# Transformer trunk: gated recurrent mixer, relative-bias attention, two feed-forward layers, norms

A Trainium2 kernel in raw Bass, and a series of changes to it. Each change is traced through the code, then its result is given.

The kernel keeps the activations `x` in SBUF and streams the weights as numbered units through six `raw` slots. The Scalar engine splits each unit into a high part `wh` and the Pool engine into a low part `wl`, in rings of three, and the Tensor engine forms each call of `product` from three float32r matmuls into PSUM banks. The Vector engine evacuates the banks, runs the convolutions, the scan, the softmax arithmetic and the residual adds, and makes the low parts of the activations; the Scalar engine makes the high parts and evaluates the table functions. Counting semaphores such as `w_hi`, `w_lo`, `w_used`, `x_acc` and `act_lo` order the engines. Within one engine, `link` makes a dependent instruction wait for the one before it.

## The inputs

The reference program's inputs, by name, type and shape:

~~~text
x: float32 [1, 512, 1024]
norm_ab: float32 [1, 1024]
w_in_ab: float32 [1, 1024, 2048]
lru_conv_w: float32 [1, 4, 512]
lru_conv_b: float32 [1, 512]
lru_gate_r_w: float32 [1, 8, 64, 64]
lru_gate_r_b: float32 [1, 512]
lru_gate_i_w: float32 [1, 8, 64, 64]
lru_gate_i_b: float32 [1, 512]
lru_lambda: float32 [1, 512]
sgu_ln_g: float32 [1, 512]
sgu_ln_b: float32 [1, 512]
sgu_w: float32 [1, 8, 128, 128]
sgu_b: float32 [1, 8, 128]
w_out_ab: float32 [1, 1024, 1024]
norm_attn: float32 [1, 1024]
w_qkv: float32 [1, 1024, 3072]
rel_bias: float32 [1, 16, 513]
w_o: float32 [1, 1024, 1024]
norm_ffn: float32 [2, 1024]
ffn_w_up: float32 [2, 1024, 5504]
ffn_conv_w: float32 [2, 3, 5504]
ffn_conv_b: float32 [2, 5504]
ffn_w_down: float32 [2, 2752, 1024]
norm_final: float32 [1024]
~~~

## The kernel

This version passes the check below. Parts that the changes do not touch are left out, as marked.

~~~python
from contextlib import ExitStack
import numpy as np
import concourse.bass as bass
from concourse import mybir
F32 = mybir.dt.float32
F32R = mybir.dt.float32r
ACT = mybir.ActivationFunctionType
ALU = mybir.AluOpType
P = 128
D = 1024
T = 512
KT = D // P
CHUNK = 64
HEADS, HD = 16, 64
PAIRS = HEADS // 2
MAX_REL = 256
D_A = 512
MT_A = D_A // P
A_CONV = 4
GROUPS = 8
D_FF = 2752
FF_PAIRS = D_FF // P
FF_TAIL = D_FF - FF_PAIRS * P
FF_KT = FF_PAIRS + 1
EPS = 1e-6
MASKED = 1e30
RAW = 6
RING = 3
UNIT = KT * P
U_AX, U_BV, U_GATES, U_BU, U_AG0, U_SGU, U_AG1 = 0, 4, 8, 9, 13, 14, 15
U_OUT = 18
U_UP = [U_OUT + KT, 0]
U_DOWN = [U_UP[0] + 2 * FF_PAIRS + 1, 0]
U_QKV = U_DOWN[0] + 3 * KT
U_WO = U_QKV + 3 * PAIRS
U_UP[1] = U_WO + KT
U_DOWN[1] = U_UP[1] + 2 * FF_PAIRS + 1
UNITS = U_DOWN[1] + 3 * KT
DOWN_KT = [8, 8, FF_KT - 16]
N_NORMS = 5
C_GAIN = 0
C_FFN = C_GAIN + N_NORMS * KT
FFN_COLS = FF_KT * 8
C_LRU = C_FFN + 2 * FFN_COLS
N_PARAMS = C_LRU + MT_A * 8
EXT = T + P
EXT_CLIP = T - MAX_REL - 1
STAT_BANK = 7
MIX_BANKS = [0, 1, 2, 5]
SIDE_BANKS = [6, 7, 3, 4]
UP_BANKS = [0, 1, 2, 5, 6, 7]
ATT_PROJ_BANKS = [0, 1]
SCORE_BANKS = [2, 3, 4]
TR_BANKS = [7, 6]
AV_BANK = 5
RES_BANKS = [[3, 4], [3, 4], [0, 1], [3, 4]]
Y_ORDER = [0, 4, 5, 6, 7, 1, 2, 3]
SCORE_GROUPS = [[(3, 0)], [(2, 0), (0, 384)], [(1, 0)]]
P_OFF = [0, 128, 384, 768]
P_COLS = 1280
TR_GROUPS = [[(0, 0), (1, 0), (2, 0), (3, 0)], [(1, 1), (2, 1), (3, 1), (3, 3)], [(2, 2), (3, 2)]]
TR_OFF = [0, 512, 1024]
KEY_OFF = [0, 512, 1024, 896]
class Steps:
    def __init__(self, sem):
        self.sem, self.n, self.turn, self.per = sem, 0, None, 0
    def enter(self, turn, per):
        self.turn, self.per, self.at = turn, per, self.n
    def leave(self, turns):
        assert self.n - self.at == self.per, (self.n - self.at, self.per)
        self.n, self.turn = self.at + turns * self.per, None
    def value(self):
        return self.n if self.turn is None else self.turn * self.per + self.n
def trunk(nc, x_in, weights, params, rel_rev, ln_g, ln_b, sgu_b, out):
    ctx = ExitStack()
    with ctx:
        def persistent(name, shape, dt):
            return ctx.enter_context(nc.sbuf_tensor(name, shape, dt))
        def sem(name):
            return ctx.enter_context(nc.semaphore(name))
        x = persistent("x", [P, KT, T], F32)
        xh = persistent("xh", [P, KT, T], F32R)
        xl = persistent("xl", [P, KT, T], F32R)
        raw = persistent("raw", [P, RAW, UNIT], F32)
        wh = persistent("wh", [P, RING, KT, P], F32R)
        wl = persistent("wl", [P, RING, KT, P], F32R)
        par = persistent("par", [P, N_PARAMS], F32)
        ident = persistent("ident", [P, P], F32)
        mean_w = persistent("mean_w", [P, P], F32R)
        rstd = persistent("rstd", [P, T], F32)
        acc = persistent("acc", [P, T], F32)
        acch = persistent("acch", [P, T], F32R)
        accl = persistent("accl", [P, T], F32R)
        sq = persistent("sq", [P, 2, T], F32)
        small = persistent("small", [P, 49], F32)
        eps = small[:, 0:1]
        idle = small[:, 1:2]
        neg_min = small[:, 2:10]
        psums = small[:, 10:18]
        lru_rate = small[:, 18:22]
        ln_mv = small[:, 22:30].rearrange("p (n c) -> p n c", c=2)
        ln_var = small[:, 30:34]
        ln_rstd = small[:, 34:38]
        ln_tmp = small[:, 38:42]
        idle2 = small[:, 42:43]
        gate_word = small[:, 43:49]
        bn6 = persistent("bn6", [P, 4, 6], F32)
        root, newt = sq[:, 0], sq[:, 1]
        with ExitStack() as phase:
            def mixer(name, shape, dt):
                return phase.enter_context(nc.sbuf_tensor(name, shape, dt))
            base_y = nc.sbuf_base
            yh = mixer("yh", [P, KT, T], F32R)
            yl = mixer("yl", [P, KT, T], F32R)
            decay = nc.alloc_sbuf_tensor_at("decay", [P, MT_A, T], F32, offset=base_y)
            expm = nc.alloc_sbuf_tensor_at("expm", [P, MT_A, T], F32, offset=base_y + KT * T * 4)
            mxh = mixer("mxh", [P, MT_A, T], F32R)
            mxl = mixer("mxl", [P, MT_A, T], F32R)
# ... lines 119 to 129 left out
        with ExitStack() as phase:
            def ffn_mem(name, shape, dt):
                return phase.enter_context(nc.sbuf_tensor(name, shape, dt))
            ah = ffn_mem("ah", [P, FF_KT, T], F32R)
            al = ffn_mem("al", [P, FF_KT, T], F32R)
            ub = [ffn_mem(f"ub{i}", [P, 2 + T], F32) for i in range(2)]
            cg = ffn_mem("cg", [P, T], F32)
            cu = ffn_mem("cu", [P, T], F32)
        with ExitStack() as phase:
            def att_mem(name, shape, dt):
                return phase.enter_context(nc.sbuf_tensor(name, shape, dt))
# ... lines 141 to 155 left out
        bank = [ctx.enter_context(nc.psum_tensor(f"bank{i}", [P, T], F32)) for i in range(8)]
        ext_d = nc.dram_tensor("ext_scratch", (HEADS, EXT), F32).ap()
        bias_d = nc.dram_tensor("bias_scratch", (HEADS, P, T), F32).ap()
# ... lines 159 to 186 left out
        def gain(norm, m):
            return par[:, bass.ds(m + (C_GAIN + norm * KT), 1)] if not isinstance(m, int) \
                else par[:, C_GAIN + norm * KT + m:C_GAIN + norm * KT + m + 1]
        def lru_par(m, k):
            return par[:, C_LRU + 8 * m + k:C_LRU + 8 * m + k + 1]
        def tile_of(buf, m):
            return buf[:, m] if isinstance(m, int) else buf[:, bass.ds(m, 1), :]
        block = ctx.enter_context(nc.Block())
        @block.sync
        def _(sp):
            def load_unit(c, turn=0):
                n = c + RAW * turn
                if c >= RAW or not isinstance(turn, int):
                    sp.wait_ge(w_lo, n - (RAW - 1))
                at = weights[n] if isinstance(n, int) else weights[bass.ds(n, 1)].rearrange("u p c -> (u p) c")
                sp.dma_start(raw[:, c % RAW, :], at).then_inc(raw_in[c % RAW], 16)
            sp.dma_start(par[:], params).then_inc(par_in, 16)
            for i in range(4):
# ... lines 205 to 240 left out
        def _(pool):
            steps = Steps(pool_step)
            def link(ins):
                ins.then_inc(pool_step, 1)
                steps.n += 1
                pool.wait_ge(pool_step, steps.value())
            def split_lo(c, turn=0):
                pool.wait_ge(w_hi, c + 1 + RAW * turn)
                nc.gpsimd.tensor_tensor(
                    wl[:, c % RING].rearrange("p k c -> p (k c)"), raw[:, c % RAW],
                    wh[:, c % RING].rearrange("p k c -> p (k c)"), ALU.subtract).then_inc(w_lo, 1)
            nc.gpsimd.memset(eps, EPS).then_inc(const_done, 1)
            nc.gpsimd.memset(idle, 0.0).then_inc(const_done, 1)
            nc.gpsimd.memset(mean_w[:].bitcast(F32), 1.0 / D).then_inc(const_done, 1)
            split_lo(0)
            split_lo(1)
            link(nc.gpsimd.memset(ident[:], 0.0))
            nc.gpsimd.affine_select(out=ident[:], in_=ident[:], compare_op=ALU.not_equal, fill=1.0, base=0,
                                    pattern=[[-1, P]], channel_multiplier=1).then_inc(ident_done, 1)
            split_lo(2)
            nc.gpsimd.memset(maskt[:], MASKED).then_inc(maskt_done, 1)
            for c in range(3, U_AG0):
                split_lo(c)
            pool.wait_ge(raw_in[U_SGU % RAW], 16 * (U_SGU // RAW + 1))
            pool.wait_ge(w_lo, U_AG0)
            nc.gpsimd.memset(raw[CHUNK:P, U_SGU % RAW].rearrange("p (g i) -> p g i", g=GROUPS)[:, :, 0:CHUNK],
                             0.0).then_inc(sgu_masked, 1)
            pool.wait_ge(sgu_masked, 1)
            split_lo(U_AG0)
            pool.wait_ge(ln_in, 16 * 4)
            for n in range(4):
                pool.wait_ge(ln_norm, n + 1)
                link(nc.gpsimd.tensor_tensor(vg[:, n], vg[:, n], lng[:], ALU.mult))
                nc.gpsimd.tensor_tensor(vg[:, n], vg[:, n], lnb[:], ALU.add).then_inc(ln_affine, 1)
            for c in range(U_SGU, 3 * RAW):
                split_lo(c)
            with pool.Fori(0, UNITS // RAW - 3) as turn:
                for c in range(3 * RAW, 4 * RAW):
                    split_lo(c, turn)
            pool.wait_ge(rstd_done, 5)
            pool.wait_ge(x_hi, 5 * KT)
            for m in range(1, KT, 2):
                nc.gpsimd.tensor_tensor(x[:, m], x[:, m], rstd[:], ALU.mult).then_inc(out_pool, 1)
        @block.scalar
        def _(act):
            def split_hi(c, turn=0):
                if c >= UNITS:
                    return
                act.wait_ge(raw_in[c % RAW], 16 * (c // RAW + 1) + 16 * turn)
                if c == U_SGU:
                    act.wait_ge(sgu_masked, 1)
                if c >= RING:
                    act.wait_ge(w_used, c - (RING - 1) + RAW * turn)
                nc.scalar.activation(wh[:, c % RING].rearrange("p k c -> p (k c)"), raw[:, c % RAW],
                                     ACT.Copy).then_inc(w_hi, 1)
            def norm_tile(norm, m, even):
                xm = tile_of(x, m)
                if norm or m >= 2:
                    act.wait_ge(x_acc, norm * KT + m - 1)
                if norm < 4:
                    nc.scalar.activation(tile_of(xh, m), xm, ACT.Copy, scale=gain(norm, m)).then_inc(x_hi, 1)
                nc.scalar.activation(tile_of(sq, even) if isinstance(m, int) else sq[:, even:even + 1, :],
                                     xm, ACT.Square).then_inc(x_sq, 1)
                if norm == 4:
                    nc.scalar.activation(xm, xm, ACT.Copy, scale=gain(norm, m)).then_inc(x_hi, 1)
            def statistics(norm):
                act.wait_ge(x_acc, (norm + 1) * KT)
                nc.scalar.activation(acch[:], acc[:], ACT.Copy).then_inc(acc_hi, 1)
                act.wait_ge(stat_mm, norm + 1)
                nc.scalar.activation(root, bank[STAT_BANK][:], ACT.Sqrt, bias=eps).then_inc(root_done, 1)
            def preload(func):
                nc.scalar.activation(idle2, idle, func)
# ... lines 313 to 323 left out
            for m in range(MT_A):
                split_hi(U_AX + m + 3)
                act.wait_ge(ax_conv, m + 1)
                nc.scalar.activation(mxh[:, m], axc[:, m], ACT.Copy).then_inc(ax_hi, 1)
            for m in range(MT_A):
# ... lines 329 to 362 left out
            def gelu_gate(m):
                act.wait_ge(mix_free, 3 * MT_A + m + 1)
                nc.scalar.activation(axp[:, 0:T], axp[:, 0:T], ACT.Gelu_apprx_tanh).then_inc(gelu_g, 1)
            def split_y(s):
                act.wait_ge(y_prod, s + 1)
                src = rec if Y_ORDER[s] < MT_A else vg
                nc.scalar.activation(yh[:, Y_ORDER[s]], src[:, Y_ORDER[s] % MT_A], ACT.Copy).then_inc(y_hi, 1)
# ... lines 370 to 379 left out
            def residual_tiles(first_unit, stage):
                for m in range(KT):
                    split_hi(first_unit + m + 3)
                    act.wait_ge(x_ready, stage * KT + m + 1)
                    norm_tile(stage + 1, m, m % 2)
                statistics(stage + 1)
            def ffn(layer):
                preload(ACT.Silu)
                base = U_UP[layer]
                def gate_up(j, turn):
                    split_hi(base + 2 * j + 3, turn)
                    act.wait_ge(conv_done[layer], 2 * j + 1 + RAW * turn)
                    nc.scalar.activation(cg[:], cg[:], ACT.Silu).then_inc(silu_done[layer], 1)
                    split_hi(base + 2 * j + 4, turn)
                    act.wait_ge(prod_done[layer], j + 1 + 3 * turn)
                    nc.scalar.activation(tile_of(ah, j + 3 * turn), cu[:] if isinstance(turn, int) else
                                         cu[:].rearrange("p (a t) -> p a t", a=1), ACT.Copy).then_inc(act_hi[layer], 1)
                with act.Fori(0, FF_PAIRS // 3) as turn:
                    for j in range(3):
                        gate_up(j, turn)
                split_hi(base + 2 * FF_PAIRS + 3)
                act.wait_ge(conv_done[layer], 2 * FF_PAIRS + 1)
                nc.scalar.activation(cg[0:FF_TAIL], cg[0:FF_TAIL], ACT.Silu).then_inc(silu_done[layer], 1)
                act.wait_ge(prod_done[layer], FF_KT)
                nc.scalar.activation(ah[0:FF_TAIL, FF_PAIRS], cu[0:FF_TAIL], ACT.Copy).then_inc(act_hi[layer], 1)
                base = U_DOWN[layer]
                stage = 1 + 2 * layer
                def down(mm, turn):
                    for u in range(3):
                        split_hi(base + 3 * mm + u + 3, turn)
                    act.wait_ge(x_ready, stage * KT + mm + 1 + 2 * turn)
                    norm_tile(stage + 1, mm + 2 * turn, mm)
# ... lines 412 to 425 left out
            def load_bias(c, turn=0):
                pair2 = 2 * c + 4 * turn
                if c >= 2:
                    act.wait_ge(score_out, 8 * (c - 1) + 16 * turn)
                src = bias_d[pair2:pair2 + 2] if isinstance(turn, int) else bias_d[bass.ds(pair2, 2)]
                act.dma_start(bias[:, c % 2], src.rearrange("h p t -> p h t")).then_inc(bias_in[c % 2], 16)
            def split_qk(c, turn, which):
                act.wait_ge(qkv_out, 3 * c + which + 1 + 6 * turn)
                nc.scalar.activation((kh if which else qh)[:, c % 2], (k_sb if which else q_sb)[:],
                                     ACT.Copy).then_inc(qk_hi, 1)
            def exponentials(c, turn, hh):
                head = 2 * c + hh
                for s, i in enumerate((3, 2, 0, 1)):
                    act.wait_ge(score_out, 4 * head + s + 1 + 16 * turn)
                    blk = p_sb[:, hh, P_OFF[i]:P_OFF[i] + P * (i + 1)]
                    nc.scalar.activation(blk, blk, ACT.Exp, scale=-1.0, bias=neg_min[:, 4 * hh + i:4 * hh + i + 1],
                                         accum_out=psums[:, 4 * hh + i:4 * hh + i + 1]).then_inc(exp_done, 1)
# ... lines 443 to 453 left out
            def split_o(c, turn, hh):
                act.wait_ge(av_mm, 2 * c + hh + 1 + 4 * turn)
                half = slice(HD * hh, HD * hh + HD)
                pair = c + 2 * turn
                dst = oh[half, pair] if isinstance(turn, int) else oh[half, bass.ds(pair, 1), :]
                src = bank[AV_BANK][half, :]
                nc.scalar.activation(dst, src if isinstance(turn, int) else src.rearrange("p (a t) -> p a t", a=1),
                                     ACT.Copy).then_inc(o_hi, 1)
# ... lines 462 to 488 left out
            split_hi(U_QKV + 5)
            attend(0, 0, True)
            attend(1, 0, True)
            with act.Fori(0, PAIRS // 2 - 2) as turn:
                attend(2, turn, True)
                attend(3, turn, True)
            attend(PAIRS - 2, 0, True)
            attend(PAIRS - 1, 0, False)
            residual_tiles(U_WO, 2)
            ffn(1)
        @block.vector
        def _(dve):
            steps = Steps(dve_step)
            def link(ins):
                ins.then_inc(dve_step, 1)
                steps.n += 1
                dve.wait_ge(dve_step, steps.value())
            stt = nc.vector.scalar_tensor_tensor
            tt = nc.vector.tensor_tensor
            ts = nc.vector.tensor_scalar
            def norm_tile(norm, m, even):
                if norm < 4:
                    dve.wait_ge(x_hi, norm * KT + m + 1)
                    stt(tile_of(xl, m), tile_of(x, m), gain(norm, m), tile_of(xh, m),
                        ALU.mult, ALU.subtract).then_inc(x_lo, 1)
                dve.wait_ge(x_sq, norm * KT + m + 1)
                if norm or m:
                    dve.wait_ge(x_acc, norm * KT + m)
                tt(acc[:], acc[:], sq[:, even], ALU.add).then_inc(x_acc, 1)
            def statistics(norm):
                dve.wait_ge(acc_hi, norm + 1)
                tt(accl[:], acc[:], acch[:], ALU.subtract).then_inc(acc_lo, 1)
                dve.wait_ge(root_done, norm + 1)
                link(nc.vector.reciprocal(rstd[:], root))
                link(tt(newt, rstd[:], rstd[:], ALU.mult))
                link(stt(newt, bank[STAT_BANK][:], EPS, newt, ALU.add, ALU.mult))
                link(ts(newt, newt, -0.5, 1.5, ALU.mult, ALU.add))
                tt(rstd[:], rstd[:], newt, ALU.mult).then_inc(rstd_done, 1)
                dve.wait_ge(rstd_done, norm + 1)
                if norm < 4:
                    link(nc.vector.memset(acc[:], 0.0))
            lam = par[:, C_LRU:C_LRU + 8 * MT_A].rearrange("p (m k) -> p m k", k=8)[:, :, 7]
            dve.wait_ge(par_in, 16)
            link(ts(ln_rstd, lam, -1.0, None, ALU.mult))
            tt(ln_var, lam, ln_rstd, ALU.max).then_inc(lam_abs, 1)
            dve.wait_ge(lam_exp, 1)
            link(ts(ln_var, ln_tmp, 2.0, None, ALU.add))
            link(nc.vector.reciprocal(ln_var, ln_var))
            link(tt(ln_tmp, ln_tmp, ln_var, ALU.mult))
            link(tt(ln_var, ln_tmp, ln_tmp, ALU.mult))
            link(ts(lru_rate, ln_var, 1.0 / 17, None, ALU.mult))
            for k in range(15, 2, -2):
                link(stt(lru_rate, lru_rate, 1.0 / k, ln_var, ALU.add, ALU.mult))
            link(stt(lru_rate, lru_rate, 1.0, ln_tmp, ALU.add, ALU.mult))
            link(ts(ln_rstd, ln_rstd, 0.0, None, ALU.max))
            link(stt(lru_rate, lru_rate, 2.0, ln_rstd, ALU.mult, ALU.add))
            link(ts(lru_rate, lru_rate, -8.0, None, ALU.mult))
            assert steps.n == LRU_STEPS, steps.n
            link(nc.vector.memset(acc[:], 0.0))
            link(nc.vector.memset(axp[:, 0:A_CONV - 1], 0.0))
            for m in range(KT):
                norm_tile(0, m, m % 2)
            dve.wait_ge(rel_in, 16)
            link(ts(ext[:, 0:EXT_CLIP], relt[:, 0:1].to_broadcast([HEADS, EXT_CLIP]), -1.0, None, ALU.mult))
            ts(ext[:, EXT_CLIP:EXT], relt[:, 0:EXT - EXT_CLIP], -1.0, None, ALU.mult).then_inc(ext_done, 1)
            statistics(0)
            def scaled_out(unit, dst):
                index = unit if unit < U_GATES else unit - 1 if unit <= U_AG0 else unit - 2
                dve.wait_ge(w_used, unit + 1)
                tt(dst, bank[MIX_BANKS[index % 4]][:], rstd[:], ALU.mult).then_inc(mix_free, 1)
                dve.wait_ge(mix_free, index + 1)
            def conv_lo(m):
                dve.wait_ge(ax_hi, m + 1)
                tt(mxl[:, m], axc[:, m], mxh[:, m], ALU.subtract).then_inc(ax_lo, 1)
            for m in range(MT_A):
                if m:
                    dve.wait_ge(ax_conv, m)
                scaled_out(U_AX + m, axp[:, A_CONV - 1:])
                link(ts(axc[:, m], axp[:, 3:3 + T], lru_par(m, 3), lru_par(m, 4), ALU.mult, ALU.add))
                link(stt(axc[:, m], axp[:, 2:2 + T], lru_par(m, 2), axc[:, m], ALU.mult, ALU.add))
                link(stt(axc[:, m], axp[:, 1:1 + T], lru_par(m, 1), axc[:, m], ALU.mult, ALU.add))
                stt(axc[:, m], axp[:, 0:T], lru_par(m, 0), axc[:, m], ALU.mult, ALU.add).then_inc(ax_conv, 1)
                if m:
                    conv_lo(m - 1)
            conv_lo(MT_A - 1)
            for m in range(MT_A):
                scaled_out(U_BV + m, vg[:, m])
            for m in range(MT_A):
                dve.wait_ge(gate_sig, 2 * m + 2)
# ... lines 578 to 582 left out
            for n in range(4):
                dve.wait_ge(tr_mm, n + 1)
                link(nc.vector.bn_stats(bn6[:, n], bank[SIDE_BANKS[n]][:]))
                link(nc.vector.bn_aggr(ln_mv[:, n], bn6[:, n]))
            ts(ln_var, ln_mv[:, :, 1], EPS, None, ALU.add).then_inc(ln_var_done, 1)
            dve.wait_ge(ln_root, 1)
            link(nc.vector.reciprocal(ln_rstd, ln_rstd))
            link(tt(ln_tmp, ln_rstd, ln_rstd, ALU.mult))
            link(tt(ln_tmp, ln_tmp, ln_var, ALU.mult))
# ... lines 592 to 596 left out
            def recurrence(m):
                dve.wait_ge(expm_root, m + 1)
                link(tt(expm[:, m], expm[:, m], axc[:, m], ALU.mult))
                link(nc.vector.tensor_tensor_scan(rec[:, m], decay[:, m], expm[:, m], 0.0, ALU.mult, ALU.add))
            def v_split_lo(n):
                dve.wait_ge(v_hi, n + 1)
                tt(mxl[:, n], vg[:, n], mxh[:, n], ALU.subtract).then_inc(v_lo, 1)
# ... lines 604 to 615 left out
            def gated(m):
                scaled_out(U_AG0 if m == 0 else U_AG1 + m - 1, axp[:, 0:T])
                dve.wait_ge(gelu_g, m + 1)
                tt(rec[:, m], rec[:, m], axp[:, 0:T], ALU.mult).then_inc(y_prod, 1)
            def y_split_lo(s):
                src = rec if Y_ORDER[s] < MT_A else vg
                dve.wait_ge(y_hi, s + 1)
                tt(yl[:, Y_ORDER[s]], src[:, Y_ORDER[s] % MT_A], yh[:, Y_ORDER[s]], ALU.subtract).then_inc(y_lo, 1)
            gated(0)
            y_split_lo(0)
            for gp in range(GROUPS // 2):
                for half in range(2):
# ... lines 628 to 633 left out
                    for g in range(2):
# ... lines 635 to 637 left out
                        if g:
                            ins.then_inc(sgu_free, 1)
                        else:
                            link(ins)
                dve.wait_ge(sgu_free, 2 * gp + 2)
# ... lines 643 to 648 left out
                gated(m)
                y_split_lo(4 + m)
            def residual_tiles(first_unit, stage):
                for m in range(KT):
                    dve.wait_ge(w_used, first_unit + m + 1)
                    tt(x[:, m], x[:, m], bank[RES_BANKS[stage][m % 2]][:], ALU.add).then_inc(x_ready, 1)
                    norm_tile(stage + 1, m, m % 2)
                statistics(stage + 1)
            def ffn(layer):
                base = U_UP[layer]
                for b in ub:
                    link(nc.vector.memset(b[:, 0:2], 0.0))
                def conv(t, turn, u, c, at):
                    dve.wait_ge(w_used, base + t + 1 + RAW * turn)
                    tt(u[:, 2:], bank[UP_BANKS[t % 6]][:], rstd[:], ALU.mult).then_inc(up_free[layer], 1)
                    dve.wait_ge(up_free[layer], t + 1 + RAW * turn)
                    tap = [par[:, bass.ds(at + k, 1)] if not isinstance(at, int) else par[:, at + k:at + k + 1]
                           for k in range(4)]
                    link(ts(c[:], u[:, 2:2 + T], tap[2], tap[3], ALU.mult, ALU.add))
                    link(stt(c[:], u[:, 1:1 + T], tap[1], c[:], ALU.mult, ALU.add))
                    stt(c[:], u[:, 0:T], tap[0], c[:], ALU.mult, ALU.add).then_inc(conv_done[layer], 1)
                cols = C_FFN + layer * FFN_COLS
                with dve.Fori(0, FF_PAIRS // 3) as turn:
                    steps.enter(turn, 12)
                    for j in range(3):
                        conv(2 * j, turn, ub[0], cg, cols + 8 * j + 24 * turn)
                        conv(2 * j + 1, turn, ub[1], cu, cols + 8 * j + 4 + 24 * turn)
                        dve.wait_ge(silu_done[layer], j + 1 + 3 * turn)
                        dve.wait_ge(conv_done[layer], 2 * j + 2 + 6 * turn)
                        tt(cu[:], cg[:], cu[:], ALU.mult).then_inc(prod_done[layer], 1)
                        dve.wait_ge(act_hi[layer], j + 1 + 3 * turn)
                        pair = j + 3 * turn
                        tt(al[:, bass.ds(pair, 1), :], cu[:].rearrange("p (a t) -> p a t", a=1),
                           ah[:, bass.ds(pair, 1), :], ALU.subtract).then_inc(act_lo[layer], 1)
                        dve.wait_ge(act_lo[layer], pair + 1)
                    steps.leave(FF_PAIRS // 3)
                conv(2 * FF_PAIRS, 0, ub[0], cg, cols + 8 * FF_PAIRS)
                dve.wait_ge(conv_done[layer], 2 * FF_PAIRS + 1)
                link(nc.vector.tensor_copy(cu[0:FF_TAIL], cg[FF_TAIL:P]))
                dve.wait_ge(silu_done[layer], FF_KT)
                tt(cu[0:FF_TAIL], cg[0:FF_TAIL], cu[0:FF_TAIL], ALU.mult).then_inc(prod_done[layer], 1)
                dve.wait_ge(act_hi[layer], FF_KT)
                tt(al[0:FF_TAIL, FF_PAIRS], cu[0:FF_TAIL], ah[0:FF_TAIL, FF_PAIRS],
                   ALU.subtract).then_inc(act_lo[layer], 1)
                stage = 1 + 2 * layer
                base_d = U_DOWN[layer]
                with dve.Fori(0, KT // 2) as turn:
                    for mm in range(2):
                        dve.wait_ge(w_used, base_d + 3 * mm + 3 + RAW * turn)
# ... lines 698 to 704 left out
            def qkv_evacuate(c, turn, which):
                dve.wait_ge(w_used, U_QKV + 3 * c + which + 1 + RAW * turn)
                ps = bank[ATT_PROJ_BANKS[(c + which) % 2]]
                if which == 0:
                    stt(q_sb[:], ps[:], -(HD ** -0.5), rstd[:], ALU.mult, ALU.mult).then_inc(qkv_out, 1)
                else:
                    tt((k_sb, v_sb)[which - 1][:], ps[:], rstd[:], ALU.mult).then_inc(qkv_out, 1)
            def qk_split_lo(c, turn, which):
                dve.wait_ge(qk_hi, 2 * c + which + 1 + 4 * turn)
                hi, lo, src = (kh, kl, k_sb) if which else (qh, ql, q_sb)
                tt(lo[:, c % 2], src[:], hi[:, c % 2], ALU.subtract).then_inc(qk_lo, 1)
            def scores(c, turn, hh):
                head = 2 * c + hh
                s = 0
                if hh == 0:
                    dve.wait_ge(bias_in[c % 2], 16 * (c // 2 + 1) + 16 * turn)
                if c >= 1 or not isinstance(turn, int):
                    dve.wait_ge(ptr_mm, 7 * (c - 1) + 3 * hh + 4 + 14 * turn)
                for g, group in enumerate(SCORE_GROUPS):
                    dve.wait_ge(score_mm, 3 * head + g + 1 + 12 * turn)
                    nc.vector.memset(gate_word[:, 3 * hh + g:3 * hh + g + 1], 0.0)
                    for i, col in group:
                        n = P * (i + 1)
                        nc.vector.tensor_tensor_reduce(
                            out=p_sb[:, hh, P_OFF[i]:P_OFF[i] + n],
                            in0=bank[SCORE_BANKS[g]][:, col:col + n], in1=bias[:, c % 2, hh, T - n:T],
                            scale=1.0, scalar=3.0e38, op0=ALU.add, op1=ALU.min,
                            accum_out=neg_min[:, 4 * hh + i:4 * hh + i + 1]).then_inc(score_out, 1)
                        s += 1
            def normalise(c, turn, hh):
                head = 2 * c + hh
                for s, i in enumerate((3, 2, 0, 1)):
                    dve.wait_ge(exp_done, 4 * head + s + 1 + 16 * turn)
                    r = psums[:, 4 * hh + i:4 * hh + i + 1]
                    nc.vector.reciprocal(r, r).then_inc(rsum_inv, 1)
                    dve.wait_ge(rsum_inv, 4 * head + s + 1 + 16 * turn)
                    blk = p_sb[:, hh, P_OFF[i]:P_OFF[i] + P * (i + 1)]
                    ts(blk, blk, r, None, ALU.mult).then_inc(p_norm, 1)
            def transposed_split_lo(c, turn, t):
                dve.wait_ge(ptr_hi, 7 * c + t + 1 + 14 * turn)
                src = bank[TR_BANKS[(c + t) % 2]]
                if t == 0:
                    tt(vl[:], src[:], vh[:], ALU.subtract).then_inc(ptr_lo, 1)
                    return
                hh, g = (t - 1) // 3, (t - 1) % 3
                n = P * len(TR_GROUPS[g])
                tt(ptl[:, hh, TR_OFF[g]:TR_OFF[g] + n], src[:, 0:n], pth[:, hh, TR_OFF[g]:TR_OFF[g] + n],
                   ALU.subtract).then_inc(ptr_lo, 1)
            def o_split_lo(c, turn, hh):
                dve.wait_ge(o_hi, 2 * c + hh + 1 + 4 * turn)
                half = slice(HD * hh, HD * hh + HD)
                pair = c + 2 * turn
                src = bank[AV_BANK][half, :]
                if isinstance(turn, int):
                    tt(ol[half, pair], src, oh[half, pair], ALU.subtract).then_inc(o_lo, 1)
                else:
                    tt(ol[half, bass.ds(pair, 1), :], src.rearrange("p (a t) -> p a t", a=1),
                       oh[half, bass.ds(pair, 1), :], ALU.subtract).then_inc(o_lo, 1)
            def attend(c, turn, following):
                transposed_split_lo(c, turn, 0)
# ... lines 765 to 801 left out
        def _(pe):
            def product(dst, w_hi_part, w_lo_part, m_hi, m_lo, first, last):
                nc.tensor.matmul(dst, w_hi_part, m_hi, start=first, stop=False)
                nc.tensor.matmul(dst, w_hi_part, m_lo, start=False, stop=False)
                return nc.tensor.matmul(dst, w_lo_part, m_hi, start=False, stop=last)
            def tiles(dst, unit, ks, first, last, src=(None, None)):
                mh, ml = src
                slot = unit % RING
                for n, k in enumerate(ks):
                    ins = product(dst, wh[:, slot, k], wl[:, slot, k], mh[:, k], ml[:, k],
                                  first and n == 0, last and n == len(ks) - 1)
                return ins
            def whole(unit, b, turn=0, src=None):
                pe.wait_ge(w_lo, unit + 1 + RAW * turn)
                tiles(bank[b][:], unit, range(KT), True, True, src or (xh, xl)).then_inc(w_used, 1)
            def first_units(unit, banks, norm):
                a, b = bank[banks[0]][:], bank[banks[1]][:]
                src = (xh, xl)
                pe.wait_ge(w_lo, unit + 1)
                for k in range(KT - 1):
                    pe.wait_ge(x_lo, norm * KT + k + 1)
                    tiles(a, unit, [k], k == 0, False, src)
                pe.wait_ge(w_lo, unit + 2)
                tiles(b, unit + 1, range(4), True, False, src)
                statistics(norm)
                tiles(b, unit + 1, range(4, KT - 1), False, False, src)
                pe.wait_ge(x_lo, (norm + 1) * KT)
                tiles(a, unit, [KT - 1], False, True, src).then_inc(w_used, 1)
                tiles(b, unit + 1, [KT - 1], False, True, src).then_inc(w_used, 1)
            def statistics(norm):
                pe.wait_ge(acc_lo, norm + 1)
                nc.tensor.matmul(bank[STAT_BANK][:], mean_w[:], acch[:], start=True, stop=False)
                nc.tensor.matmul(bank[STAT_BANK][:], mean_w[:], accl[:], start=False, stop=True).then_inc(stat_mm, 1)
            pe.wait_ge(const_done, 3)
            first_units(U_AX, MIX_BANKS, 0)
# ... lines 837 to 840 left out
            slot = U_GATES % RING
            pe.wait_ge(w_lo, U_GATES + 1)
            for item in range(2 * MT_A):
                m, g = item // 2, item % 2
# ... lines 845 to 851 left out
                ins = product(bank[SIDE_BANKS[item % 4]][:], wh[:, slot, k], wl[:, slot, k],
                              mxh[:, m], mxl[:, m], True, True)
                ins.then_inc(w_used if item == 2 * MT_A - 1 else gates_mm, 1)
            pe.wait_ge(ident_done, 1)
            pe.wait_ge(gelu_v, MT_A)
# ... lines 857 to 865 left out
            slot = U_SGU % RING
            pe.wait_ge(w_lo, U_SGU + 1)
            for item in range(GROUPS):
                gp, half = item // 2, item % 2
# ... lines 870 to 875 left out
                for n in range(2):
                    ins = product(bank[SIDE_BANKS[item % 4]][:, 256 * n:256 * n + 256],
                                  mxh[:, 2 * half + n, P * gp:P * gp + P], mxl[:, 2 * half + n, P * gp:P * gp + P],
                                  wh[:, slot, 2 * gp:2 * gp + 2].rearrange("p a b -> p (a b)"),
                                  wl[:, slot, 2 * gp:2 * gp + 2].rearrange("p a b -> p (a b)"), True, True)
                ins.then_inc(w_used if item == GROUPS - 1 else sgu_mm, 1)
            for c in range(U_AG1, U_OUT):
                pe.wait_ge(mix_free, c - 2 - 3)
                whole(c, MIX_BANKS[(c - 2) % 4])
            def residual_start(unit, banks, src, order, ready):
                for b in range(2):
                    pe.wait_ge(w_lo, unit + b + 1)
                    for n, k in enumerate(order[:-1]):
                        ready(n)
                        tiles(bank[banks[b]][:], unit + b, [k], n == 0, False, src)
                ready(KT - 1)
                for b in range(2):
                    tiles(bank[banks[b]][:], unit + b, [order[-1]], False, True, src).then_inc(w_used, 1)
            def residual_rest(unit, stage, src):
                for m in range(2, KT):
                    pe.wait_ge(x_ready, stage * KT + m - 1)
                    whole(unit + m, RES_BANKS[stage][m % 2], src=src)
# ... lines 898 to 900 left out
            def ffn(layer):
# ... lines 902 to 909 left out
                with pe.Fori(0, FF_PAIRS // 3 - 1) as turn:
                    for t in range(6):
                        pe.wait_ge(up_free[layer], t + 1 + 6 * turn)
                        whole(base + 6 + t, UP_BANKS[t], turn)
                pe.wait_ge(up_free[layer], 2 * FF_PAIRS - 5)
                whole(base + 2 * FF_PAIRS, UP_BANKS[0])
                stage = 1 + 2 * layer
                base = U_DOWN[layer]
                with pe.Fori(0, KT // 2) as turn:
                    for mm in range(2):
                        dst = bank[RES_BANKS[stage][mm]][:]
                        pe.wait_ge(x_ready, stage * KT + mm - 1 + 2 * turn)
                        for u in range(3):
                            unit = base + 3 * mm + u
                            slot = unit % RING
                            pe.wait_ge(w_lo, unit + 1 + RAW * turn)
                            for k in range(DOWN_KT[u]):
                                kt = 8 * u + k
                                rows = P if kt < FF_PAIRS else FF_TAIL
                                if mm == 0:
                                    pe.wait_ge(act_lo[layer], kt + 1)
                                ins = product(dst, wh[0:rows, slot, k], wl[0:rows, slot, k],
                                              ah[0:rows, kt], al[0:rows, kt], kt == 0, kt == FF_KT - 1)
                            ins.then_inc(w_used, 1)
            ffn(0)
            def transpose_v(c, turn):
                if c >= 1 or not isinstance(turn, int):
                    pe.wait_ge(ptr_lo, 7 * c - 1 + 14 * turn)
                pe.wait_ge(qkv_out, 3 * c + 3 + 6 * turn)
                for n in range(4):
                    ins = nc.tensor.transpose(bank[TR_BANKS[c % 2]][:, P * n:P * n + P], v_sb[:, P * n:P * n + P],
                                              ident[:])
                ins.then_inc(ptr_mm, 1)
# ... lines 943 to 956 left out
            def transpose_p(c, turn, t):
                hh, g = (t - 1) // 3, (t - 1) % 3
                if g == 0:
                    pe.wait_ge(p_norm, 4 * (2 * c + hh) + 4 + 16 * turn)
                if t >= 2 or c >= 1 or not isinstance(turn, int):
                    pe.wait_ge(ptr_lo, 7 * c + t - 1 + 14 * turn)
                for n, (i, j) in enumerate(TR_GROUPS[g]):
                    ins = nc.tensor.transpose(bank[TR_BANKS[(c + t) % 2]][:, P * n:P * n + P],
                                              p_sb[:, hh, P_OFF[i] + P * j:P_OFF[i] + P * j + P], ident[:])
                ins.then_inc(ptr_mm, 1)
            def weighted_v(c, turn, hh):
                pe.wait_ge(ptr_lo, 7 * c + 3 * hh + 4 + 14 * turn)
                if c + hh >= 1 or not isinstance(turn, int):
                    pe.wait_ge(o_lo, 2 * c + hh + 4 * turn)
                for j in range(4):
                    src = slice(KEY_OFF[j], KEY_OFF[j] + T - P * j)
                    ins = product(bank[AV_BANK][:, P * j:T], vh[:, P * j:P * j + P], vl[:, P * j:P * j + P],
                                  pth[:, hh, src], ptl[:, hh, src], j == 0, j == 3)
                ins.then_inc(av_mm, 1)
            def project(c, turn, which, ks=range(KT)):
                unit = U_QKV + 3 * c + which
                first, last = ks[0] == 0, ks[-1] == KT - 1
                if first:
                    pe.wait_ge(w_lo, unit + 1 + RAW * turn)
                    if 3 * c + which >= 2 or not isinstance(turn, int):
                        pe.wait_ge(qkv_out, 3 * c + which - 1 + 6 * turn)
                ins = tiles(bank[ATT_PROJ_BANKS[(c + which) % 2]][:], unit, ks, first, last, (xh, xl))
                if last:
                    ins.then_inc(w_used, 1)
# ... lines 986 to 1002 left out
            def next_pair(c, turn):
                parts = [(0, range(KT)), (1, range(4)), (1, range(4, KT)), (2, range(4)), (2, range(4, KT))]
                return lambda n: project(c + 1, turn, *parts[n])
# ... lines 1006 to 1014 left out
            def output_part(n):
                b, ks = [(0, (0, 1, 2)), (0, (3, 4)), (0, (5, 6)), (1, (0, 1, 2, 3)), (1, (4, 5, 6))][n]
                if n in (0, 3):
                    pe.wait_ge(w_lo, U_WO + b + 1)
                    pe.wait_ge(qkv_out, 3 * PAIRS)
                if n in (0, 1, 2):
                    pe.wait_ge(o_lo, 2 * ks[-1] + 2)
                tiles(bank[RES_BANKS[2][b]][:], U_WO + b, ks, ks[0] == 0, False, (oh, ol))
            attend(PAIRS - 1, 0, output_part)
            pe.wait_ge(o_lo, HEADS)
            for b in range(2):
                tiles(bank[RES_BANKS[2][b]][:], U_WO + b, [KT - 1], False, True, (oh, ol)).then_inc(w_used, 1)
            residual_rest(U_WO, 2, (oh, ol))
            ffn(1)
            statistics(4)
LRU_STEPS = 17
def column_tiles(w):
    return w.reshape(KT, P, -1, P).transpose(2, 1, 0, 3)
# ... lines 1033 to 1043 left out
    def up(w):
        g = column_tiles(w[:, 0:FF_PAIRS * P])
        u = column_tiles(w[:, D_FF:D_FF + FF_PAIRS * P])
        pairs = np.stack([g, u], 1).reshape(2 * FF_PAIRS, P, KT, P)
        tail = np.concatenate([w[:, FF_PAIRS * P:D_FF], w[:, D_FF + FF_PAIRS * P:]], 1)
        return [pairs, column_tiles(tail)]
    def down(w):
        full = np.concatenate([w, np.zeros((3 * D - D_FF, D), w.dtype)], 0)
        return full.reshape(3, KT, P, KT, P).transpose(3, 0, 2, 1, 4).reshape(3 * KT, P, KT, P)
# ... lines 1053 to 1069 left out
def kernel(**inputs):
# ... lines 1071 to 1087 left out
    args = [nc.dram_tensor(n, v.shape, mybir.dt.from_np(v.dtype), kind="ExternalInput").ap()
            for n, v in arrays.items()]
    out = nc.dram_tensor("out", (P, KT, T), F32, kind="ExternalOutput").ap()
# ... lines 1091 to 1094 left out
~~~

## The check

Each version is built for the chip and then run in the instruction-level simulator with its race detector on. The run must end, and the outputs must be finite and agree with the reference within bounds. A version can fail by a data race (a PSUM bank conflict among them), a semaphore race, a deadlock, NaN or inf, wrong values, a read of memory that it has not written, or a refusal by the build. The simulator fills memory that was never written with NaN and refuses most reads of bytes that still belong to an earlier tile.

## Change 1, to the kernel above

This one passes the check and is taken as given; some later changes start from it.

~~~diff
--- before.py
+++ after.py
@@ -295,8 +295,7 @@
                                      ACT.Copy).then_inc(w_hi, 1)
             def norm_tile(norm, m, even):
                 xm = tile_of(x, m)
-                if norm or m >= 2:
-                    act.wait_ge(x_acc, norm * KT + m - 1)
+                act.wait_ge(x_acc, norm * KT + m - 1) if not (norm == 0 and isinstance(m, int) and m < 2) else None
                 if norm < 4:
                     nc.scalar.activation(tile_of(xh, m), xm, ACT.Copy, scale=gain(norm, m)).then_inc(x_hi, 1)
                 nc.scalar.activation(tile_of(sq, even) if isinstance(m, int) else sq[:, even:even + 1, :],
@@ -512,8 +511,7 @@
                     stt(tile_of(xl, m), tile_of(x, m), gain(norm, m), tile_of(xh, m),
                         ALU.mult, ALU.subtract).then_inc(x_lo, 1)
                 dve.wait_ge(x_sq, norm * KT + m + 1)
-                if norm or m:
-                    dve.wait_ge(x_acc, norm * KT + m)
+                dve.wait_ge(x_acc, norm * KT + m)
                 tt(acc[:], acc[:], sq[:, even], ALU.add).then_inc(x_acc, 1)
             def statistics(norm):
                 dve.wait_ge(acc_hi, norm + 1)
~~~

## Change 2, on top of change 1

~~~diff
--- before.py
+++ after.py
@@ -92,7 +92,7 @@
         acch = persistent("acch", [P, T], F32R)
         accl = persistent("accl", [P, T], F32R)
         sq = persistent("sq", [P, 2, T], F32)
-        small = persistent("small", [P, 49], F32)
+        small = persistent("small", [P, 48], F32)
         eps = small[:, 0:1]
         idle = small[:, 1:2]
         neg_min = small[:, 2:10]
@@ -103,7 +103,6 @@
         ln_rstd = small[:, 34:38]
         ln_tmp = small[:, 38:42]
         idle2 = small[:, 42:43]
-        gate_word = small[:, 43:49]
         bn6 = persistent("bn6", [P, 4, 6], F32)
         root, newt = sq[:, 0], sq[:, 1]
         with ExitStack() as phase:
@@ -262,10 +261,8 @@
             for c in range(3, U_AG0):
                 split_lo(c)
             pool.wait_ge(raw_in[U_SGU % RAW], 16 * (U_SGU // RAW + 1))
-            pool.wait_ge(w_lo, U_AG0)
             nc.gpsimd.memset(raw[CHUNK:P, U_SGU % RAW].rearrange("p (g i) -> p g i", g=GROUPS)[:, :, 0:CHUNK],
                              0.0).then_inc(sgu_masked, 1)
-            pool.wait_ge(sgu_masked, 1)
             split_lo(U_AG0)
             pool.wait_ge(ln_in, 16 * 4)
             for n in range(4):
@@ -551,6 +548,7 @@
             ts(ext[:, EXT_CLIP:EXT], relt[:, 0:EXT - EXT_CLIP], -1.0, None, ALU.mult).then_inc(ext_done, 1)
             statistics(0)
             def scaled_out(unit, dst):
+                proj = {U_AX: 0, U_BV: MT_A}
                 index = unit if unit < U_GATES else unit - 1 if unit <= U_AG0 else unit - 2
                 dve.wait_ge(w_used, unit + 1)
                 tt(dst, bank[MIX_BANKS[index % 4]][:], rstd[:], ALU.mult).then_inc(mix_free, 1)
@@ -559,8 +557,6 @@
                 dve.wait_ge(ax_hi, m + 1)
                 tt(mxl[:, m], axc[:, m], mxh[:, m], ALU.subtract).then_inc(ax_lo, 1)
             for m in range(MT_A):
-                if m:
-                    dve.wait_ge(ax_conv, m)
                 scaled_out(U_AX + m, axp[:, A_CONV - 1:])
                 link(ts(axc[:, m], axp[:, 3:3 + T], lru_par(m, 3), lru_par(m, 4), ALU.mult, ALU.add))
                 link(stt(axc[:, m], axp[:, 2:2 + T], lru_par(m, 2), axc[:, m], ALU.mult, ALU.add))
@@ -656,7 +652,7 @@
                 base = U_UP[layer]
                 for b in ub:
                     link(nc.vector.memset(b[:, 0:2], 0.0))
-                def conv(t, turn, u, c, at):
+                def conv(t, turn, u, c, at, signal=True):
                     dve.wait_ge(w_used, base + t + 1 + RAW * turn)
                     tt(u[:, 2:], bank[UP_BANKS[t % 6]][:], rstd[:], ALU.mult).then_inc(up_free[layer], 1)
                     dve.wait_ge(up_free[layer], t + 1 + RAW * turn)
@@ -678,7 +674,6 @@
                         pair = j + 3 * turn
                         tt(al[:, bass.ds(pair, 1), :], cu[:].rearrange("p (a t) -> p a t", a=1),
                            ah[:, bass.ds(pair, 1), :], ALU.subtract).then_inc(act_lo[layer], 1)
-                        dve.wait_ge(act_lo[layer], pair + 1)
                     steps.leave(FF_PAIRS // 3)
                 conv(2 * FF_PAIRS, 0, ub[0], cg, cols + 8 * FF_PAIRS)
                 dve.wait_ge(conv_done[layer], 2 * FF_PAIRS + 1)
@@ -720,7 +715,6 @@
                     dve.wait_ge(ptr_mm, 7 * (c - 1) + 3 * hh + 4 + 14 * turn)
                 for g, group in enumerate(SCORE_GROUPS):
                     dve.wait_ge(score_mm, 3 * head + g + 1 + 12 * turn)
-                    nc.vector.memset(gate_word[:, 3 * hh + g:3 * hh + g + 1], 0.0)
                     for i, col in group:
                         n = P * (i + 1)
                         nc.vector.tensor_tensor_reduce(
~~~

The change removes `gate_word` and its memsets, the Pool waits around the `sgu_masked` memset, the `ax_conv` wait before `scaled_out` and the `act_lo` wait closing each feed-forward pair, and adds unused names. Two things are to be checked: whether `conv` rewrites `cu` only after the subtraction into `al` has read it, and whether `scaled_out` overwrites `axp` only after the preceding convolution has read it.

Each pair's subtraction into `al` is the last read of `cu`, and the next write of `cu` is the first `ts` of the following odd `conv`, or after pair 20 the tail's `tensor_copy`, which stands behind the awaited `conv_done[layer]` of a later instruction. Between the subtraction and that `ts` stand a whole even `conv` and the `tt` into `ub[1]`, whose `up_free[layer]` increment is awaited in front of that `ts`. The Trainium skill's PSUM page gives the VectorE queue as strict FIFO, so that awaited completion covers the subtraction, and `cu` is safe.

`scaled_out` writes columns 3 to 514 of `axp`; the convolution's last `stt` reads columns 0 to 511. The three taps before it are linked, but this `stt` increments only `ax_conv`. At `m` = 0 no `conv_lo` is issued, so the next Vector instruction is the `tt` for unit 1. Its only wait is `w_used` at 2, which `first_units` reaches without regard to `ax_conv`. Nothing orders the overwrite after the read: a data race on `axp`.

The Pool memset of `raw` also lost its order after the split of unit 12. That split needs `w_hi` at 13, hence `w_used` at 10, which counts the gate products of unit 8 on `mxh` and `mxl`, made from all four convolutions, so the `axp` race is met first.

Verdict: it fails with a data race.

Result: the version failed with a data race.

~~~text
RaceCondition: Single-core race (core 0)
WRITE(axp) without proper synchronization with prior op READ(axp) which is DVE instruction #50, but this WRITE is only synchronized with DVE instructions through #49.
Prior Instruction I-1590 : DVE TensorScalarPtr wait:S[dve_step]>=28 out=[dt.float32@axc_set:[[2048, 128], [1, 512]]] in=[dt.float32@axp_set:[[515, 128], [1, 512]], dt.float32@par_set+392:[[424, 128], [1, 1]], dt.float32@axc_set:[[2048, 128], [1, 512]]] op0=AluOpType.mult reverse0=False op1=AluOpType.add reverse1=False apply_transpose=False is_tensor_scalar_addr=False is_scalar_tensor_tensor=True is_tensor_tensor_scan=False negate_second_output=False  update:S[ax_conv]++1
[cut]
~~~

## Change 3, on top of change 1

~~~diff
--- before.py
+++ after.py
@@ -92,7 +92,7 @@
         acch = persistent("acch", [P, T], F32R)
         accl = persistent("accl", [P, T], F32R)
         sq = persistent("sq", [P, 2, T], F32)
-        small = persistent("small", [P, 49], F32)
+        small = persistent("small", [P, 48], F32)
         eps = small[:, 0:1]
         idle = small[:, 1:2]
         neg_min = small[:, 2:10]
@@ -103,7 +103,6 @@
         ln_rstd = small[:, 34:38]
         ln_tmp = small[:, 38:42]
         idle2 = small[:, 42:43]
-        gate_word = small[:, 43:49]
         bn6 = persistent("bn6", [P, 4, 6], F32)
         root, newt = sq[:, 0], sq[:, 1]
         with ExitStack() as phase:
@@ -551,6 +550,7 @@
             ts(ext[:, EXT_CLIP:EXT], relt[:, 0:EXT - EXT_CLIP], -1.0, None, ALU.mult).then_inc(ext_done, 1)
             statistics(0)
             def scaled_out(unit, dst):
+                proj = {U_AX: 0, U_BV: MT_A}
                 index = unit if unit < U_GATES else unit - 1 if unit <= U_AG0 else unit - 2
                 dve.wait_ge(w_used, unit + 1)
                 tt(dst, bank[MIX_BANKS[index % 4]][:], rstd[:], ALU.mult).then_inc(mix_free, 1)
@@ -559,8 +559,7 @@
                 dve.wait_ge(ax_hi, m + 1)
                 tt(mxl[:, m], axc[:, m], mxh[:, m], ALU.subtract).then_inc(ax_lo, 1)
             for m in range(MT_A):
-                if m:
-                    dve.wait_ge(ax_conv, m)
+                dve.wait_ge(ax_conv, m)
                 scaled_out(U_AX + m, axp[:, A_CONV - 1:])
                 link(ts(axc[:, m], axp[:, 3:3 + T], lru_par(m, 3), lru_par(m, 4), ALU.mult, ALU.add))
                 link(stt(axc[:, m], axp[:, 2:2 + T], lru_par(m, 2), axc[:, m], ALU.mult, ALU.add))
@@ -656,7 +655,7 @@
                 base = U_UP[layer]
                 for b in ub:
                     link(nc.vector.memset(b[:, 0:2], 0.0))
-                def conv(t, turn, u, c, at):
+                def conv(t, turn, u, c, at, written=0):
                     dve.wait_ge(w_used, base + t + 1 + RAW * turn)
                     tt(u[:, 2:], bank[UP_BANKS[t % 6]][:], rstd[:], ALU.mult).then_inc(up_free[layer], 1)
                     dve.wait_ge(up_free[layer], t + 1 + RAW * turn)
@@ -670,7 +669,8 @@
                     steps.enter(turn, 12)
                     for j in range(3):
                         conv(2 * j, turn, ub[0], cg, cols + 8 * j + 24 * turn)
-                        conv(2 * j + 1, turn, ub[1], cu, cols + 8 * j + 4 + 24 * turn)
+                        conv(2 * j + 1, turn, ub[1], cu, cols + 8 * j + 4 + 24 * turn,
+                             j + 3 * turn)
                         dve.wait_ge(silu_done[layer], j + 1 + 3 * turn)
                         dve.wait_ge(conv_done[layer], 2 * j + 2 + 6 * turn)
                         tt(cu[:], cg[:], cu[:], ALU.mult).then_inc(prod_done[layer], 1)
@@ -678,9 +678,8 @@
                         pair = j + 3 * turn
                         tt(al[:, bass.ds(pair, 1), :], cu[:].rearrange("p (a t) -> p a t", a=1),
                            ah[:, bass.ds(pair, 1), :], ALU.subtract).then_inc(act_lo[layer], 1)
-                        dve.wait_ge(act_lo[layer], pair + 1)
                     steps.leave(FF_PAIRS // 3)
-                conv(2 * FF_PAIRS, 0, ub[0], cg, cols + 8 * FF_PAIRS)
+                conv(2 * FF_PAIRS, 0, ub[0], cg, cols + 8 * FF_PAIRS, FF_PAIRS)
                 dve.wait_ge(conv_done[layer], 2 * FF_PAIRS + 1)
                 link(nc.vector.tensor_copy(cu[0:FF_TAIL], cg[FF_TAIL:P]))
                 dve.wait_ge(silu_done[layer], FF_KT)
@@ -720,7 +719,6 @@
                     dve.wait_ge(ptr_mm, 7 * (c - 1) + 3 * hh + 4 + 14 * turn)
                 for g, group in enumerate(SCORE_GROUPS):
                     dve.wait_ge(score_mm, 3 * head + g + 1 + 12 * turn)
-                    nc.vector.memset(gate_word[:, 3 * hh + g:3 * hh + g + 1], 0.0)
                     for i, col in group:
                         n = P * (i + 1)
                         nc.vector.tensor_tensor_reduce(
~~~

The change removes `gate_word` and its memsets, makes the `ax_conv` wait unconditional, removes the Vector engine's `act_lo` wait, and passes `conv` a `written` count that its body does not use. Two things are to be checked: whether each `tensor_tensor_reduce` in `scores` starts only after the `score_mm` value it needs, and whether `conv` rewrites `cu` only after the subtraction into `al` has read it.

In `scores`, group `g` begins with `dve.wait_ge(score_mm, 3 * head + g + 1 + 12 * turn)`, and the group's `tensor_tensor_reduce` follows directly. The groups hold 1, 2 and 1 blocks, each reading, beside `bias`, only `bank[SCORE_BANKS[g]]`. The wait holds the first reduce of a group, and the second reduce of group 1 stands behind the first on a queue that the Trainium skill's PSUM page calls strict FIFO. No reduce starts before its count. The remaining slices of `small` end at column 43, so 48 columns hold them.

The last read of `cu` in a pair is the subtraction into `al`, itself behind the `act_hi[layer]` wait that covers the Scalar engine's copy. Before the next odd `conv` writes `cu`, the Vector engine executes an even `conv` and the `tt` into `ub[1]`, and waits for that `tt` through `up_free[layer]` at `t + 1 + RAW * turn`. In a FIFO queue this awaited completion lies behind the subtraction. After pair 20 the tail's `tensor_copy` into `cu` waits for `conv_done[layer]` at 43, an instruction also issued after the last subtraction.

Verdict: it passes the check.

Result: the version passed the check.

## Change 4, on top of change 3

~~~diff
--- before.py
+++ after.py
@@ -559,7 +559,6 @@
                 dve.wait_ge(ax_hi, m + 1)
                 tt(mxl[:, m], axc[:, m], mxh[:, m], ALU.subtract).then_inc(ax_lo, 1)
             for m in range(MT_A):
-                dve.wait_ge(ax_conv, m)
                 scaled_out(U_AX + m, axp[:, A_CONV - 1:])
                 link(ts(axc[:, m], axp[:, 3:3 + T], lru_par(m, 3), lru_par(m, 4), ALU.mult, ALU.add))
                 link(stt(axc[:, m], axp[:, 2:2 + T], lru_par(m, 2), axc[:, m], ALU.mult, ALU.add))
@@ -661,6 +660,7 @@
                     dve.wait_ge(up_free[layer], t + 1 + RAW * turn)
                     tap = [par[:, bass.ds(at + k, 1)] if not isinstance(at, int) else par[:, at + k:at + k + 1]
                            for k in range(4)]
+                    dve.wait_ge(act_lo[layer], written)
                     link(ts(c[:], u[:, 2:2 + T], tap[2], tap[3], ALU.mult, ALU.add))
                     link(stt(c[:], u[:, 1:1 + T], tap[1], c[:], ALU.mult, ALU.add))
                     stt(c[:], u[:, 0:T], tap[0], c[:], ALU.mult, ALU.add).then_inc(conv_done[layer], 1)
~~~

The change deletes the `ax_conv` wait before `scaled_out` in the `MT_A` loop and adds to `conv` a wait for `act_lo` to reach `written`. Two things are to be checked: whether `scaled_out` overwrites `axp` only after the preceding convolution's last read of it, and whether each `written` value is reachable when `conv` waits and covers the last read of `cu`.

`scaled_out(U_AX + m, axp[:, A_CONV - 1:])` writes columns 3 to 514 of `axp`, and the last `stt` of the convolution reads `axp[:, 0:T]`, columns 0 to 511. The three taps before that `stt` go through `link`, so each is awaited through `dve_step`. The `stt` itself increments only `ax_conv`. At `m` = 0 the guard `if m:` skips `conv_lo`, so the next Vector instruction is the `tt` of unit 1. It waits for `w_used` at 2, which the Tensor engine reaches in `first_units` with no dependence on `ax_conv`. The Trainium skill's VectorE page says the flush between two Vector instructions is not a data-visibility fence. The overwrite of columns 3 to 511 has no order after the read.

In `conv`, `written` is 0 for the even calls of the pairs, `j + 3 * turn` for the odd ones and 21 for the tail. `act_lo[layer]` has exactly one increment per earlier pair, all issued before the wait, and the wait stands in front of the first write of `c`. That place holds, but the convolutions of the mixer run first, and `axp` is raced at `m` = 1.

Verdict: it fails with a data race.

Result: the version failed with a data race.

~~~text
RaceCondition: Single-core race (core 0)
WRITE(axp) without proper synchronization with prior op READ(axp) which is DVE instruction #50, but this WRITE is only synchronized with DVE instructions through #49.
Prior Instruction I-1592 : DVE TensorScalarPtr wait:S[dve_step]>=28 out=[dt.float32@axc_set:[[2048, 128], [1, 512]]] in=[dt.float32@axp_set:[[515, 128], [1, 512]], dt.float32@par_set+392:[[424, 128], [1, 1]], dt.float32@axc_set:[[2048, 128], [1, 512]]] op0=AluOpType.mult reverse0=False op1=AluOpType.add reverse1=False apply_transpose=False is_tensor_scalar_addr=False is_scalar_tensor_tensor=True is_tensor_tensor_scan=False negate_second_output=False  update:S[ax_conv]++1
[cut]
~~~
